# Two-layer modulated transformer with attention, dense FFN, convolution and routed experts

A Trainium2 kernel in Tile, and a series of changes to it. Each change is traced through the code, then its result is given.

The kernel keeps the residual rows in `x` and runs attention, a dense feed-forward, a convolution block and eight routed experts over them, splitting most matmul operands into high and low `F32R` parts. `sp` streams weights into the `raw` tiles of `raw1` (five slots) and `raw2` (three slots), and `take` hands the split weights out in order. `pe` accumulates into PSUM tiles of the four-deep pools `acc` and `pm`, while `act` and `dve` evacuate, normalise and split. `Unit` objects slip the modulation projections in between: `sum` into PSUM, `copy` to SBUF, `turn` back into the same PSUM tile, then `add` into `ada`. Tile derives the waits from the reads and writes of each tile, and a tile keeps its slot from its first write to its last access.

## The inputs

The reference program's inputs, by name, type and shape:

~~~text
x: float32 [1, 256, 1024]
c: float32 [1, 1024]
ctx: float32 [1, 256, 1024]
c_ctx: float32 [1024]
ada_w: float32 [2, 1024, 6144]
ada_b: float32 [2, 6144]
norm1_g: float32 [2, 1024]
norm2_g: float32 [2, 1024]
attn_w_in: float32 [1, 1024, 1536]
attn_w_out: float32 [1, 1024, 1024]
qnorm_a: float32 [1, 64]
knorm_a: float32 [1, 64]
qnorm_b: float32 [1, 64]
knorm_b: float32 [1, 64]
sink_b: float32 [1, 8]
ffn_w_gate: float32 [1, 1024, 2816]
ffn_w_up: float32 [1, 1024, 2816]
ffn_w_down: float32 [1, 2816, 1024]
conv_w_in: float32 [1, 1024, 3072]
conv_w: float32 [1, 3, 1024]
conv_w_out: float32 [1, 1024, 1024]
router_w: float32 [1, 1024, 8]
moe_w_gate: float32 [1, 8, 1024, 3584]
moe_w_up: float32 [1, 8, 1024, 3584]
moe_w_down: float32 [1, 8, 3584, 1024]
~~~

## The kernel

This version passes the check below. Parts that the changes do not touch are left out, as marked.

~~~python
from contextlib import ExitStack
import numpy as np
import concourse.bass as bass
import concourse.tile as tile
from concourse import mybir
F32 = mybir.dt.float32
F32R = mybir.dt.float32r
I32 = mybir.dt.int32
AF = mybir.ActivationFunctionType
OP = mybir.AluOpType
AX = mybir.AxisListType
D = 1024
KD = D // 128
S = 256
NT = S // 128
NE = 8
FC = 512
NFC = 3584 // FC
NG = 2816 // 256
EPS = 1e-6
NEG = -1e30
V_C, V_CC, V_N1, V_N2, V_AB, V_CW, V_R = 0, 1, (2, 4), (3, 5), (6, 12), 18, 21
C_TRI, C_M0, C_M1, C_IO, C_COS, C_SIN, C_NSIN, C_LT8, C_END = (0, 128, 256, 384, 512, 576, 640, 704, 768)
def trunk(ctx, tc, i, out, dbg=None):
# ... lines 25 to 27 left out
    def pool(name, bufs, space=None, side="left"):
        kw = {"space": space} if space else {"side": side}
        return tc.tile_pool(name=name, bufs=bufs, reuse_waits="tile", **kw)
    PS = bass.MemoryType.PSUM
# ... lines 32 to 35 left out
    def acc():
        return cur["acc"].tile([128, 512], F32, name="acc")
    def pm():
        return cur["pm"].tile([128, 512], F32, name="pm")
    def dump(name, ap):
        if name in dbg:
            sp.dma_start(dbg[name], ap)
    raws = [(raw1, 5)]
    turn = [0]
    def load(src, n=2048):
        order = [p for p, b in raws for _ in range(b)]
        p = order[turn[0] % len(order)]
        turn[0] += 1
        t = p.tile([128, 2048], F32, name="raw")
        sp.dma_start(t[:, :n], src)
        return t
    def parts(r, p):
        hi = p.tile([128, 1024], F32R, name="hi")
        lo = p.tile([128, 1024], F32R, name="lo")
        act.activation(hi, r, AF.Copy)
        dve.tensor_sub(lo, r, hi.bitcast(F32))
        return hi, lo
# ... lines 58 to 70 left out
    LEAD = 7
    FIRST = 4 + 3 * NG + 16
# ... lines 73 to 85 left out
    def take(lead=LEAD):
        feed(used[0] + lead)
        used[0] += 1
        return ready.pop(used[0] - 1)
    vec = const.tile([128, 29, 8], F32, name="vec")
    cid = const.tile([128, 130], F32, name="cid")
    cst = const.tile([128, C_END], F32, name="cst")
    x = const.tile([128, NT, D], F32, name="x")
    ident, sel = cid[:, 0:128], cid[:, 128:130]
    iota = cst[:, C_IO:C_IO + 128]
    epsd = const.tile([128, 1], F32, name="epsd")
    eps64 = const.tile([128, 1], F32, name="eps64")
    one = const.tile([128, 1], F32, name="one")
    spad = const.tile([128, KD, 32], F32, name="spad")
    ada = [const.tile([128, 6, KD, 2], F32, name=f"ada{l}") for l in range(2)]
    amod = {(l, n): const.tile([128, KD, 2], F32, name=f"amod{l}{n}") for l in range(2) for n in range(2)}
    def modulate(l, n, ks=slice(0, KD)):
        w = ks.stop - ks.start
        g = vec[:, (V_N1 if n == 0 else V_N2)[l], ks]
        r = 1 if l else 2
        dve.scalar_tensor_tensor(amod[l, n][:, ks, 0:r], ada[l][:, 3 * n + 1, ks, 0:r], 1.0,
                                 g[:, :, None].to_broadcast([128, w, r]), op0=OP.add, op1=OP.mult)
    pending = [(8 + 4 * (w - 2) + j, 0, w, j) for w in range(2, 6) for j in range(4)]
    pending += [(24 + 4 * w + j, 1, w, j) for w in range(6) for j in range(4)]
    def ada_sum(raw, ps):
        raw = raw.rearrange("p (k c) -> p k c", k=KD)
        for h in range(2):
            for q in range(4):
                kk = h * 4 + q
                pe.matmul(ps[q * 32:(q + 1) * 32, 0:256], spad[:, kk, :], raw[:, kk, :],
                          start=(h == 0), stop=(h == 1), tile_position=(0, q * 32))
    def ada_copy(ps):
        sb = small.tile([128, 256], F32, name="adasb")
        act.copy(sb, ps[:, 0:256])
        return sb
    def ada_turn(ps, sb):
        for m in range(2):
            pe.matmul(ps[:, 2 * m:2 * m + 2], sb[:, m * 128:(m + 1) * 128], sel, start=True, stop=True)
    def ada_add(ps, l, ws, k0):
        if len(ws) == 2:
            dst, bias = ada[l][:, ws[0]:ws[1] + 1, k0, :], vec[:, V_AB[l] + ws[0]:V_AB[l] + ws[1] + 1, k0]
        else:
            dst, bias = ada[l][:, ws[0], k0:k0 + 2, :], vec[:, V_AB[l] + ws[0], k0:k0 + 2]
        dve.tensor_add(dst, ps[:, 0:4].rearrange("p (m r) -> p m r", m=2), bias[:, :, None].to_broadcast([128, 2, 2]))
    class Unit:
        def __init__(self, n=0):
            self.idx, self.l, self.w, self.j = pending.pop(n)
            self.raw = load(i["ada_w"][self.idx])
        def sum(self, ps):
            self.ps = ps
            ada_sum(self.raw, ps)
        def copy(self):
            self.sb = ada_copy(self.ps)
        def turn(self):
            ada_turn(self.ps, self.sb)
        def finish(self):
            self.turn()
            self.add()
        def add(self):
            ada_add(self.ps, self.l, (self.w,), 2 * self.j)
            if self.j == 3 and self.w in (1, 4):
                modulate(self.l, (self.w - 1) // 3)
    quick = {}
    def ada_vector():
        idx, l, w, j = pending.pop(0)
        raw = load(i["ada_w"][idx]).rearrange("p (k c) -> p k c", k=KD)
        if j == 0:
            quick["a"] = ph.tile([128, 4, 256], F32, name="adav", bufs=1)
# ... lines 154 to 167 left out
    def gate_rows(l, w, hs=(0, 1), g=None):
        g = g or cur["gate"].tile([128, D], F32, name="g")
# ... lines 170 to 176 left out
    def root(st, ss):
        if ss.shape[1] == 2:
            dve.tensor_add(ss[:, 0:1], ss[:, 0:1], ss[:, 1:2])
        act.activation(st, ss[:, 0:1], AF.Sqrt, bias=epsd, scale=1.0 / D)
        dve.reciprocal(st, st)
    def halves(w):
        return [[p[:, 512 * h:512 * h + 512] for h in range(2)] for p in w]
    def mac(ps, hh, hl, wh, wl, first, last):
        for j, p in enumerate(ps):
            pe.matmul(p, hh, wh[j], start=first, stop=False)
        for j, p in enumerate(ps):
            pe.matmul(p, hh, wl[j], start=False, stop=False)
        for j, p in enumerate(ps):
            pe.matmul(p, hl, wh[j], start=False, stop=last)
# ... lines 191 to 195 left out
    xT = pX.enter_context(pool("xt", 1)).tile([128, KD, 512], F32, name="xT")
    vv = att.tile([128, 4, 256], F32, name="vv")
    rows = att.tile([128, 264], F32, name="rows")
    T1 = att.tile([128, NT, 4, 2, 32], F32, name="T1")
    T2 = att.tile([128, NT, 4, 2, 32], F32, name="T2")
    rq = att.tile([128, NT, 16], F32, name="rq")
    nsk = att.tile([128, 8], F32, name="nsk")
    gr = rows[:, 0:256].rearrange("p (g e c) -> p g e c", g=4, e=2)
    pH, pA, pA2, pP = ExitStack(), ExitStack(), ExitStack(), ExitStack()
    pa = pA.enter_context(pool("pa", 1, side="right"))
    hk = pH.enter_context(pool("hk", 1, side="right"))
    pa2 = pA2.enter_context(pool("pa2", 2))
    cur["acc"] = pP.enter_context(pool("accA", 6, PS))
    cur["pm"] = pP.enter_context(pool("pmA", 2, PS))
    hh = pa.tile([128, KD, S], F32R, name="hh")
    hl = pa.tile([128, KD, S], F32R, name="hl")
    qh_ = pa.tile([128, KD, 1024], F32R, name="qh_")
    ql_ = pa.tile([128, KD, 1024], F32R, name="ql_")
    class Row:
        pass
    def fetch(s, t):
        if s:
            r = pa2.tile([128, D], F32, name="xh")
            sp.dma_start(r, i["ctx"][t * 128:(t + 1) * 128, :])
            return r
        sp.dma_start(x[:, t], i["x"][t * 128:(t + 1) * 128, :])
        return x[:, t]
    def normed(src, s):
        dst = src if s else pa2.tile([128, D], F32, name="xh")
        ss = small.tile([128, 2], F32, name="ss")
# ... lines 226 to 229 left out
        st = small.tile([128, 1], F32, name="st")
# ... lines 231 to 233 left out
    def turned_rows(xh, s, t, g, ps):
        for k in range(4):
            kk = 4 * g + k
            pe.transpose(ps[:, k * 128:(k + 1) * 128], xh[:, kk * 128:(kk + 1) * 128], ident)
        dst = xT[:, 4 * g:4 * g + 4, s * 256 + t * 128:s * 256 + t * 128 + 128]
        (act.copy if t else dve.tensor_copy)(dst, ps.rearrange("p (k c) -> p k c", k=4))
    def modulated(k, s):
        c = slice(s * 256, (s + 1) * 256)
        full = pa2.tile([128, 256], F32, name="full")
        if s:
            dh, dl = (pa2.tile([128, 256], F32R, name=n, bufs=4) for n in ("ch", "cl"))
# ... lines 245 to 251 left out
    def w_in_parts(k, raw):
        kvh, kvl = (pa2.tile([128, 512], F32R, name=n, bufs=4) for n in ("kvh", "kvl"))
# ... lines 254 to 270 left out
    warm = small.tile([128, 1], F32, name="warm", bufs=1)
    act.activation(warm, epsd, AF.Sqrt)
    kvacc = [acc() for _ in range(2)]
    q0 = [acc() for _ in range(2)]
    kvacc += [acc() for _ in range(2)]
    hc, kv = {}, {}
    class Shift:
        def __init__(self, k, ps):
            self.k, self.ps = k, ps
            ada_sum(ada_raw[k], self.ps)
            self.sb = ada_copy(self.ps)
        def finish(self):
            ada_turn(self.ps, self.sb)
            ada_add(self.ps, 0, (0, 1), self.k)
            modulate(0, 0, slice(self.k, self.k + 1))
            modulated(self.k, 0)
# ... lines 287 to 294 left out
    def queries(ps, k, t, g=slice(0, 2)):
        c = slice(t * 128, (t + 1) * 128)
        w = [h[g] for h in halves((qh_[:, k], ql_[:, k]))]
        mac(ps, hh[:, k, c], hl[:, k, c], *w, k == 0, k == KD - 1)
    xh = [normed(src[0, t], 0) for t in range(NT)]
    step = Shift(0, kvacc[2])
    for g in range(2):
        for t in range(NT):
            turned_rows(xh[t], 0, t, g, pm())
        if g == 0:
            step.finish()
    kv[0] = w_in_parts(0, in_raw[0])
    step = Shift(1, kvacc[3])
    LAG = 2
    for k in range(KD):
# ... lines 310 to 319 left out
        if k == 0:
            src.update({(1, t): fetch(1, t) for t in range(NT)})
            step.finish()
        keys(k, 0)
        if k == KD - 1:
# ... lines 325 to 336 left out
        if k + 2 < KD:
            step.finish()
        if k >= LAG:
            keys(k - LAG, 3)
# ... lines 341 to 352 left out
    for k in range(KD - LAG, KD):
        for t in (2, 3):
            keys(k, t)
    pA2.close()
    def rope(dst, src, t, g, n, tmp):
        t1 = T1[:, t, g].rearrange("p g e c -> p g (e c)")
# ... lines 359 to 362 left out
        dve.tensor_add(dst, dst, tmp)
    pB = ExitStack()
    pb = pB.enter_context(pool("pb", 1))
    sqs = [hk.tile([128, 1024], F32, name="sq")] * 2
    qf = {(0, 1): xT[:, 4], (1, 0): xT[:, 6], (1, 1): xT[:, 7]}
    kTh = pb.tile([128, 4, 512], F32R, name="kTh")
    kTl = pb.tile([128, 4, 512], F32R, name="kTl")
    qT = {0: pb.tile([128, 16, 128], F32R, name="qT0")}
    class Keys:
        def __init__(self, s):
            self.s = s
            self.psum = kvacc[2 * s:2 * s + 2]
            self.sq = hk.tile([128, 2, 4, 64], F32, name="kj", bufs=2)
            for m in range(2):
                act.activation(self.sq[:, m].rearrange("p h c -> p (h c)"), self.psum[m][:, 0:256], AF.Square)
        def sums(self):
            self.ss = hk.tile([128, 8], F32, name="kss", bufs=2)
            dve.reduce_sum(self.ss, self.sq.rearrange("p m h c -> p (m h) c"), axis=AX.X)
            act.activation(self.ss, self.ss, AF.Sqrt, bias=epsd, scale=1.0 / 64)
        def values(self):
            for m in range(2):
                act.copy(vv[:, 2 - 2 * self.s + m], self.psum[m][:, 256:512])
        def heads(self):
            dve.reciprocal(self.ss, self.ss)
            kn = hk.tile([128, 2, 4, 64], F32, name="kn")
            tmp = hk.tile([128, 4, 64], F32, name="kt")
            for m in range(2):
                dve.tensor_mul(kn[:, m], self.psum[m][:, 0:256].rearrange("p (h c) -> p h c", c=64),
                               self.ss[:, 4 * m:4 * m + 4, None].to_broadcast([128, 4, 64]))
            two = lambda v: v.rearrange("p (g h) c -> p g h c", g=2)
            for m in range(2):
                if self.s:
# ... lines 395 to 411 left out
    def query_squares(srcs, t, g0=0):
        for g, src in enumerate(srcs, g0):
            act.activation(sqs[t][:, 512 * g:512 * g + 512], src, AF.Square)
    def query_sums(t, g):
        dve.reduce_sum(rq[:, t, 8 * g:8 * g + 8], sqs[t][:, 512 * g:512 * g + 512].rearrange("p (h c) -> p h c", c=64),
                       axis=AX.X)
    def query_root(t):
        act.activation(rq[:, t], rq[:, t], AF.Sqrt, bias=eps64, scale=1.0)
        dve.reciprocal(rq[:, t], rq[:, t])
    class Heads:
        def __init__(self, src, t, g):
            self.t, self.g = t, g
            self.src = src.rearrange("p (h c) -> p h c", c=64)
            self.qr = pb.tile([128, 8, 64], F32, name="qr")
            self.tmp = pb.tile([128, 8, 64], F32, name="qj")
            self.qs = pb.tile([128, 8, 2, 64], F32R, name="qs")
        def half(self, e):
            dve.tensor_mul(self.tmp[:, :, e * 32:(e + 1) * 32], self.src[:, :, (1 - e) * 32:(2 - e) * 32],
                           T2[:, self.t, self.g, e][:, None, :].to_broadcast([128, 8, 32]))
        def begin(self):
            t1 = T1[:, self.t, self.g].rearrange("p e c -> p (e c)")
            dve.tensor_mul(self.qr, self.src, t1[:, None, :].to_broadcast([128, 8, 64]))
            self.half(0)
        def add(self):
            self.half(1)
            dve.tensor_add(self.qr, self.qr, self.tmp)
        def high(self):
            act.copy(self.qs[:, :, 0], self.qr)
        def low(self):
            dve.tensor_sub(self.qs[:, :, 1], self.qr, self.qs[:, :, 0].bitcast(F32))
        def turn(self, a, ps):
            for j in range(4):
                pe.transpose(ps[:, j * 128:(j + 1) * 128],
                             self.qs[:, 4 * a + j].rearrange("p e c -> p (e c)").bitcast(F32), ident)
        def store(self, a, ps, copy):
            copy(qT[self.t][:, 8 * self.g + 4 * a:8 * self.g + 4 * a + 4], ps.rearrange("p (k c) -> p k c", k=4))
# ... lines 448 to 487 left out
    act.activation(warm, epsd, AF.Exp)
    pH.close()
    pA.close()
    pP.close()
    pP, pC, pD = ExitStack(), ExitStack(), ExitStack()
    ot = actx.enter_context(pool("ot", 1, side="right"))
    oTh, oTl = (ot.tile([128, KD, S], F32R, name=n) for n in ("oTh", "oTl"))
    cur["early"] = pD.enter_context(pool("early", 4, side="right"))
    pb2 = pC.enter_context(pool("pb2", 4, side="right"))
    qT[1] = pB.enter_context(pool("pb3", 1)).tile([128, 16, 128], F32R, name="qT1")
    cur["acc"] = ctx.enter_context(pool("acc", 4, PS))
    ptp = pP.enter_context(pool("pt", 2, PS))
    oop = pP.enter_context(pool("oo", 1, PS))
    cur["pm"] = pP.enter_context(pool("ad", 1, PS))
    mask = pb2.tile([128, NT, 128], F32R, name="mask", bufs=1)
    idr = pb2.tile([128, 128], F32R, name="idr", bufs=1)
    class Pair:
        oacc = {}
        def __init__(self, t, j):
            self.t, self.j, self.kv = t, j, j // 2
        def scores(self):
            self.banks = [acc() for _ in range(2)]
            t = self.t
            for e, ps in enumerate(self.banks):
# ... lines 512 to 517 left out
        def most(self):
            t, j = self.t, self.j
            self.mx = pb2.tile([128, 2], F32, name="mx")
# ... lines 521 to 523 left out
            if j >= 4:
                sk = nsk[:, 2 * j - 8:2 * j - 6]
                dve.tensor_tensor(self.mx, self.mx, sk, op=OP.min)
                self.ex = pb2.tile([128, 2], F32, name="ex")
                dve.tensor_sub(self.ex, self.mx, sk)
        def weights(self):
            t, j = self.t, self.j
            self.den = pb2.tile([128, 2], F32, name="den")
# ... lines 532 to 534 left out
            for e in range(2):
                p = pb2.tile([128, 512], F32, name="p", bufs=6)
# ... lines 537 to 539 left out
        def normalise(self):
            if self.j >= 4:
                dve.tensor_add(self.den, self.den, self.ex)
            dve.reciprocal(self.den, self.den)
            for e in range(2):
                dve.tensor_scalar(self.p[e], self.p[e], self.den[:, e:e + 1], None, op0=OP.mult)
        def turn(self):
            self.tp = [ptp.tile([128, 512], F32, name="pt") for _ in range(2)]
            for e in range(2):
                for kc in range(4):
                    pe.transpose(self.tp[e][:, kc * 128:(kc + 1) * 128], self.p[e][:, kc * 128:(kc + 1) * 128], ident)
        def turned(self):
            self.pts = [pb2.tile([128, 512], F32, name="pt") for _ in range(2)]
            for e in range(2):
                act.copy(self.pts[e], self.tp[e])
        def values(self):
            t, j = self.t, self.j
            if j % 4 == 0:
                Pair.oacc[t, j // 4] = oop.tile([128, 512], F32, name="oo")
            ob = Pair.oacc[t, j // 4]
            c = slice((j % 4) * 128, (j % 4) * 128 + 128)
            for kc in range(4):
                for e in range(2):
                    pe.matmul(ob[64 * e:64 * e + 64, c], vv[:, kc, self.kv * 64:self.kv * 64 + 64],
                              self.pts[e][:, kc * 128:(kc + 1) * 128], start=(kc == 0), stop=(kc == 3),
                              tile_position=(0, 64 * e))
        def finish(self):
            if self.j % 4 == 3:
                t, j = self.t, self.j
                ks, c = slice(j - 3, j + 1), slice(t * 128, (t + 1) * 128)
                v = Pair.oacc[t, j // 4].rearrange("p (k c) -> p k c", k=4)
                act.copy(oTh[:, ks, c], v)
                dve.tensor_sub(oTl[:, ks, c], v, oTh[:, ks, c].bitcast(F32))
    def out_step(t, ws, ks):
        c = slice(t * 128, (t + 1) * 128)
        for k in ks:
            mac(mix[t], oTh[:, k, c], oTl[:, k, c], *halves(ws[k]), k == 0, k == KD - 1)
    pairs = [Pair(t, j) for t in range(NT) for j in range(8)]
    NP = len(pairs)
    later = {0: (0, 1), 4: (1, 0), 8: (1, 1)}
    stored, units = [], []
    done = []
    for n in range(NP + 3):
        unit = Unit() if n < NP else None
        units.append(unit)
        new = n // 4 * 4 if n // 4 * 4 in later else None
        for f in stored:
            f()
        stored = []
        if n >= 4:
            pairs[n - 4].finish()
        for u in done:
            u.add()
        done = []
        if new == n:
            more = Heads(qf[later[n]], *later[n])
            if n:
                more.begin()
        if new is not None and n == new + 1:
            more.add()
        if new is not None and n == new + 2:
            more.low()
        if 2 <= n < NP + 2:
# ... lines 603 to 606 left out
        if unit:
            unit.sum(pm() if n > 1 else ptp.tile([128, 512], F32, name="pt"))
# ... lines 609 to 620 left out
        if n >= 3:
            pairs[n - 3].values()
        if new is not None and n == new + 1:
            more.high()
        if new is not None and n >= new + 2:
            a = n - new - 2
            ps = ptp.tile([128, 512], F32, name="pt")
            more.turn(a, ps)
            stored.append(lambda a=a, ps=ps, h=more: h.store(a, ps, act.copy))
        if unit and n:
            done = units[n - 1:] if n == 1 else [unit]
            for u in done:
                u.turn()
        if NP - 4 <= n < NP:
            feed(n - NP + 4)
        if n == NP:
            pB.close()
            pX.close()
            cur["gate"] = ctx.enter_context(pool("gbc", 1))
            cur["split"] = ctx.enter_context(pool("wsplit", 8))
            feed(7)
            mix = [[acc() for _ in range(2)] for _ in range(NT)]
            w_out = [take(0) for _ in range(KD)]
            out_step(0, w_out, range(4))
            g1 = gate_rows(0, 2, (0,))
        if n == NP + 1:
            feed(9)
            out_step(0, w_out, range(4, KD))
            gate_rows(0, 2, (1,), g1)
    pairs[-1].finish()
    pC.close()
    pP.close()
    cur["pm"] = ctx.enter_context(pool("pm", 4, PS))
    mp = ctx.enter_context(pool("mp", 1))
    mctx = ExitStack()
    mt = mctx.enter_context(pool("mt", 2))
    def add_rows(accs, g, t, h, ss):
        c = slice(512 * h, 512 * h + 512)
        tmp = mt.tile([128, 512], F32, name="rtmp")
        dve.tensor_mul(tmp, accs[t][h], g[:, c])
        dve.tensor_add(x[:, t, c], x[:, t, c], tmp)
        act.activation(tmp, x[:, t, c], AF.Square, accum_out=ss[:, h:h + 1])
    def first_rows(accs, g):
        ss = small.tile([128, 2], F32, name="ss")
        for h in range(2):
            add_rows(accs, g, 0, h, ss)
        return ss
    class Boundary:
        def __init__(self, accs, g, l, n, skip=0):
            self.accs, self.g, self.l, self.n = accs, g, l, n
            self.xs = mp.tile([128, NT, D], F32, name="xhat")
            self.units = [Unit(skip) for _ in range(4)]
        def scale(self, t, st):
            dve.tensor_scalar(self.xs[:, t, 0:512], x[:, t, 0:512], st, None, op0=OP.mult)
            act.activation(self.xs[:, t, 512:1024], x[:, t, 512:1024], AF.Copy, scale=st)
        def flip(self, t, g):
            for k in range(2):
                kk = 2 * g + k
                pe.transpose(self.turn[g][:, k, t * 128:(t + 1) * 128], self.xs[:, t, kk * 128:(kk + 1) * 128], ident)
        def hidden(self, kk, th, tl):
            ps = self.turn[kk // 2][:, kk % 2]
            a, b = amod[self.l, self.n][:, kk, 0:1], ada[self.l][:, 3 * self.n, kk, 0:1]
            full = mt.tile([128, S], F32, name="full")
            act.activation(th[:, kk], ps, AF.Identity, scale=a, bias=b)
            if kk % 2:
                act.activation(full, ps, AF.Identity, scale=a, bias=b)
            else:
                dve.tensor_scalar(full, ps, a, b, op0=OP.mult, op1=OP.add)
            dve.tensor_sub(tl[:, kk], full, th[:, kk].bitcast(F32))
        def middle(self, ss0):
            u = self.units
            ss1 = small.tile([128, 2], F32, name="ss")
            st0, st1 = (small.tile([128, 1], F32, name="st") for _ in range(2))
            root(st0, ss0)
            self.scale(0, st0)
            add_rows(self.accs, self.g, 1, 0, ss1)
            u[0].sum(acc())
            u[0].copy()
            add_rows(self.accs, self.g, 1, 1, ss1)
            u[1].sum(acc())
            u[1].copy()
            self.turn = [pm().rearrange("p (k c) -> p k c", k=2) for _ in range(4)]
            for g in range(4):
                self.flip(0, g)
            u[0].turn()
            u[2].sum(acc())
            u[1].turn()
            root(st1, ss1)
            self.scale(1, st1)
            u[0].add()
            u[1].add()
            u[2].copy()
        def next(self):
            th = ph.tile([128, KD, S], F32R, name="th", bufs=1)
            tl = ph.tile([128, KD, S], F32R, name="tl", bufs=1)
            for g in range(4):
                self.flip(1, g)
                self.hidden(2 * g, th, tl)
                self.hidden(2 * g + 1, th, tl)
                if g == 0:
                    self.units[2].turn()
                    self.units[2].add()
            ws = [take(LEAD - n) for n in range(4)]
            ps = [acc()[:, 0:S] for _ in range(4)]
            for k in range(KD):
                c = slice(k * 128, (k + 1) * 128)
                for p, (hi, lo) in zip(ps, ws):
                    pe.matmul(p, hi[:, c], th[:, k], start=(k == 0), stop=False)
                    pe.matmul(p, lo[:, c], th[:, k], start=False, stop=False)
                    pe.matmul(p, hi[:, c], tl[:, k], start=False, stop=(k == KD - 1))
            self.units[3].sum(pm())
            self.units[3].copy()
            return th, tl, ps[0:2], ps[2:4]
    def dense(ps, th, tl):
# ... lines 735 to 742 left out
    def two(v):
        hi = ph.tile([128, 512], F32R, name="yh")
        lo = ph.tile([128, 512], F32R, name="yl")
        act.copy(hi, v)
        dve.tensor_sub(lo, v, hi.bitcast(F32))
        return hi, lo
    def project(accs, y, first):
        for s in range(2):
            w = halves(take())
            for t in range(NT):
                c = slice(s * S + t * 128, s * S + (t + 1) * 128)
                mac(accs[t], y[0][:, c], y[1][:, c], *w, first and s == 0, False)
    def project_rows(accs, ws, y, t):
        for s in range(2):
            c = slice(s * S + t * 128, s * S + (t + 1) * 128)
            mac(accs[t], y[0][:, c], y[1][:, c], *halves(ws[s]), False, s == 1)
    step = Boundary(mix, g1, 0, 1)
    ss = first_rows(mix, g1)
    feed(11)
    out_step(1, w_out, range(KD))
    step.middle(ss)
    pD.close()
    actx.close()
    ph = mctx.enter_context(pool("ph", 2))
    th, tl, *first = step.next()
    dump("x1", x)
    raw2 = ctx.enter_context(pool("raw2", 3, side="right"))
    raws.append((raw2, 3))
    ffn = [[acc() for _ in range(2)] for _ in range(NT)]
    prev = None
    def columns(v):
        return [(slice(n * S, (n + 1) * S), p) for n, p in enumerate(v)] if type(v) is list else [(slice(0, 2 * S), v)]
    for g in range(NG):
# ... lines 776 to 779 left out
        if g == 1:
            step.units[3].finish()
        if g in (4, 8):
            ada_vector_turn()
        if g == 1:
            gate = gate_rows(0, 5)
        sg = ph.tile([128, 512], F32, name="sg")
        hd = ph.tile([128, 512], F32, name="hd")
# ... lines 788 to 795 left out
    act.activation(warm, epsd, AF.Sqrt)
    ws = [take(5), take(4)]
    step = Boundary(ffn, gate, 1, 0, 1)
    project_rows(ffn, ws, prev, 0)
    ss = first_rows(ffn, gate)
    project_rows(ffn, ws, prev, 1)
    step.middle(ss)
    th, tl, *first = step.next()
    dump("x2", x)
    extra[FIRST + 5] = lambda: mp.tile([128, NT, D], F32, name="xhat").rearrange("p t d -> p (t d)")
    m1 = ctx.enter_context(pool("m1", 1, side="right"))
    am, bm, rw = amod[1, 1], ada[1][:, 3], vec[:, V_R:V_R + 8, :]
    rp = m1.tile([128, KD, NE], F32, name="rp")
    br = m1.tile([128, NE], F32, name="br")
    lg = m1.tile([128, NT, NE], F32, name="lg")
    over = m1.tile([128, 1], I32, name="over")
    tri = m1.tile([128, 128], F32R, name="tri")
    ones = m1.tile([128, 128], F32R, name="ones")
    dve.tensor_copy(tri, cst[:, C_TRI:C_TRI + 128])
    dve.tensor_scalar(ones, cst[:, C_TRI:C_TRI + 128], 0.0, 1.0, op0=OP.mult, op1=OP.add)
    zp = [ph.tile([128, 2, S + 2], F32, name=f"zp{n}", bufs=1) for n in range(2)]
    for z in zp:
        dve.memset(z[:, :, 0:1], 0.0)
        dve.memset(z[:, :, S + 1:S + 2], 0.0)
    mix = [[acc() for _ in range(2)] for _ in range(NT)]
    prev = None
    for j in range(4):
# ... lines 823 to 827 left out
        cs = ph.tile([128, 2, S], F32, name="sg")
# ... lines 829 to 834 left out
        cv = ph.tile([128, 2, S], F32, name="hd")
# ... lines 836 to 852 left out
        if j == 0:
            step.units[3].finish()
            ada_vector()
        if j in (1, 2):
            ada_vector()
        if j == 2:
            dve.tensor_mul(rp, rw, am[:, :, 0:1].to_broadcast([128, KD, NE]))
            ps = pm()
            for k in range(KD):
                pe.matmul(ps[:, 0:NE], bm[:, k, 0:1].to_broadcast([128, 128]), rw[:, k], start=(k == 0),
                          stop=(k == KD - 1))
            dve.tensor_copy(br, ps[:, 0:NE])
            units = [Unit() for _ in range(2)]
    ws = [take(6), take(5)]
    rs = const.tile([128, NT], F32, name="rs")
    flat = [pm().rearrange("p (k c) -> p k c", k=2) for _ in range(4)]
    hT = ph.tile([128, KD, S], F32, name="th", bufs=1)
    sl = m1.tile([128, NT, NE], F32R, name="sl")
    pos = m1.tile([128, NT, NE], F32, name="pos")
    lt8 = cst[:, C_LT8:C_LT8 + 64].rearrange("p (a b) -> p a b", a=8)
    def flip_rows(t, g, copy):
        c = slice(t * 128, (t + 1) * 128)
        for k in range(2):
            kk = 2 * g + k
            pe.transpose(flat[g][:, k, c], x[:, t, kk * 128:(kk + 1) * 128], ident)
        copy(hT[:, 2 * g:2 * g + 2, c], flat[g][:, :, c])
    def logits(t, ks):
        for k in ks:
            pe.matmul(pl[:, t * 8:t * 8 + 8], hT[:, k, t * 128:(t + 1) * 128], rp[:, k], start=(k == 0),
                      stop=(k == KD - 1))
    def choose(t):
        dve.scalar_tensor_tensor(lg[:, t], pl[:, t * 8:t * 8 + 8], rs[:, t:t + 1], br, op0=OP.mult, op1=OP.add)
        gt = m1.tile([128, 8, 8], F32, name="gt")
        eq = m1.tile([128, 8, 8], F32, name="eq")
        rank = m1.tile([128, NE], F32, name="rank")
        lj = lg[:, t, None, :].to_broadcast([128, 8, 8])
        li = lg[:, t, :, None].to_broadcast([128, 8, 8])
        dve.tensor_tensor(eq, lj, li, op=OP.is_equal)
        dve.tensor_tensor(gt, lj, li, op=OP.is_gt)
        dve.tensor_mul(eq, eq, lt8)
        dve.tensor_add(gt, gt, eq)
        dve.reduce_sum(rank, gt, axis=AX.X)
        dve.tensor_scalar(sl[:, t], rank, 1.5, None, op0=OP.is_lt)
    project_rows(mix, ws, prev, 0)
    ss = first_rows(mix, gate)
    project_rows(mix, ws, prev, 1)
    pl = acc()
    root(rs[:, 0:1], ss)
    for g in range(4):
        flip_rows(0, g, act.copy)
    ss = small.tile([128, 2], F32, name="ss")
    add_rows(mix, gate, 1, 0, ss)
    logits(0, range(KD))
    add_rows(mix, gate, 1, 1, ss)
    for g in range(2):
        flip_rows(1, g, act.copy)
    units[0].sum(acc())
    choose(0)
    for g in range(2, 4):
        flip_rows(1, g, dve.tensor_copy if g % 2 else act.copy)
    logits(1, range(KD))
    root(rs[:, 1:2], ss)
    units[1].sum(acc())
    choose(1)
    for u in units:
        u.copy()
    slf = sl.rearrange("p t e -> p (t e)")
    pp = acc()
    pe.matmul(pp[:, 0:16], tri, slf, start=True, stop=False)
    pe.matmul(pp[:, 8:16], ones, sl[:, 0], start=False, stop=True)
    dve.scalar_tensor_tensor(pos.rearrange("p t e -> p (t e)"), pp[:, 0:16], 1.0, slf.bitcast(F32), op0=OP.add,
                             op1=OP.mult)
    mctx.close()
    me = ctx.enter_context(pool("me", 2))
    late = ExitStack()
    lp = late.enter_context(pool("late", 1))
    for n in range(2):
        extra[FIRST + 10 + n] = lambda n=n: lp.tile([128, 2048], F32, name=f"late{n}")
    gts = m1.tile([128, NT, NE], F32, name="gts")
    def gates():
        mx = m1.tile([128, NT], F32, name="mx")
        sm = m1.tile([128, NT], F32, name="sm")
        n = pm()
        pe.matmul(n[:, 0:8], ones, sl[:, 0], start=True, stop=False)
        pe.matmul(n[:, 0:8], ones, sl[:, 1], start=False, stop=True)
        dve.reduce_max(mx, lg, axis=AX.X)
        dve.tensor_sub(gts, lg, mx[:, :, None].to_broadcast([128, NT, NE]))
        act.activation(gts, gts, AF.Exp)
        dve.tensor_mul(gts, gts, sl.bitcast(F32))
        dve.reduce_sum(sm, gts, axis=AX.X)
        dve.reciprocal(sm, sm)
        dve.tensor_mul(gts, gts, sm[:, :, None].to_broadcast([128, NT, NE]))
        most = m1.tile([128, 1], F32, name="most")
        dve.reduce_max(most, n[:, 0:8], axis=AX.X)
        dve.tensor_scalar(over, most, 128.5, None, op0=OP.is_gt)
        for u in units:
            u.finish()
        dump("lg", lg)
        dump("gts", gts)
        dump("pos", pos)
    class Expert:
        pass
    def choice(E, e, scaled):
        name, n = ("os", 1) if scaled else ("oh", 2)
        c = me.tile([128, NT, 128], F32, name=name, bufs=n)
        for t in range(NT):
# ... lines 959 to 963 left out
    def gather(E, e, ks):
        if ks[0] == 0:
            E.eh = me.tile([128, KD, 128], F32R, name="eh")
            E.el = me.tile([128, KD, 128], F32R, name="el")
# ... lines 968 to 972 left out
    def gathered(E, e, ks, quick=False):
        h = me.tile([128, 512], F32, name="y", bufs=1)[:, 0:128 * len(ks)].rearrange("p (k c) -> p k c", c=128)
# ... lines 975 to 979 left out
        ks = slice(ks[0], ks[-1] + 1)
        if not quick:
            act.copy(E.eh[:, ks], h)
        dve.tensor_sub(E.el[:, ks], h, E.eh[:, ks].bitcast(F32))
        if ks.stop == KD:
            choice(E, e, False)
    def slots(E, e):
        E.ps = pm()
        for t in range(NT):
            pe.transpose(E.ps[:, t * 128:(t + 1) * 128], E.oh[:, t], ident)
        for t in range(NT):
            pe.matmul(E.ps[:, S:S + 1], E.oh[:, t], gts[:, t, e:e + 1], start=(t == 0), stop=(t == NT - 1))
    def slotted(E):
        E.ohT = me.tile([128, S], F32R, name="ohT", bufs=3)
        E.gs = me.tile([128, 1], F32, name="gs")
        act.copy(E.ohT, E.ps[:, 0:S])
        act.copy(E.gs, E.ps[:, S:S + 1])
    def flip(C):
        C.ps = pm()
        for k in range(4):
            pe.transpose(C.ps[:, k * 128:(k + 1) * 128], C.hd[:, k * 128:(k + 1) * 128], ident)
    def turned(C):
        C.dh = me.tile([128, 512], F32R, name="dh", bufs=1)
        C.dl = me.tile([128, 512], F32R, name="dl", bufs=1)
        act.copy(C.dh, C.ps)
        dve.tensor_sub(C.dl, C.ps, C.dh.bitcast(F32))
    def hidden_part(C):
        sg = me.tile([128, 512], F32, name="sg", bufs=1)
        act.activation(sg, C.g, AF.Silu)
        C.hd = me.tile([128, 512], F32, name="hd", bufs=1)
        dve.tensor_mul(C.hd, C.u, sg)
    def output(E, q):
        if "y" not in cur:
            late.close()
            cur["y"] = ctx.enter_context(pool("ys", 4))
        y = me.tile([128, 512], F32, name="y", bufs=1)
        yh = cur["y"].tile([128, 512], F32R, name="yh")
        yl = cur["y"].tile([128, 512], F32R, name="yl")
        dve.scalar_tensor_tensor(y, E.accs[q], E.gs, g2[:, 512 * q:512 * q + 512], op0=OP.mult, op1=OP.mult)
        act.copy(yh, y)
        dve.tensor_sub(yl, y, yh.bitcast(F32))
        E.ys[q] = (yh, yl)
    def scatter(pair, q, t):
        ps = pair[-1].ps = pm()
        for n, E in enumerate(pair):
            for m, y in enumerate(E.ys[q]):
                pe.matmul(ps, E.ohT[:, t * 128:(t + 1) * 128], y, start=(n + m == 0),
                          stop=(n + 1 == len(pair) and m == 1))
    def scattered(pair, q, t):
        c = slice(512 * q, 512 * q + 512)
        if "macc" not in cur:
            cur["macc"] = mp.tile([128, NT, D], F32, name="xhat")
        macc = cur["macc"]
        dve.tensor_add(macc[:, t, c], (x if pair[0] is experts[0] else macc)[:, t, c], pair[-1].ps)
    hooks = {}
    def hook(n, p, f, *a):
        hooks.setdefault((n, p), []).append((f, a))
    def run(n, p):
        for f, a in hooks.pop((n, p), []):
            f(*a)
    experts = [Expert() for _ in range(NE)]
    for e, E in enumerate(experts):
        E.ys = [None, None]
        n = e * NFC
        if e:
# ... lines 1045 to 1064 left out
    g2 = cur["gate"].tile([128, D], F32, name="g")
# ... lines 1066 to 1070 left out
    for n in range(len(chunks)):
        e, c = chunks[n]
        E = experts[e]
        if c == 0:
            E.accs = [acc(), acc()]
        C = Expert()
        C.g, C.u = pm(), pm()
# ... lines 1078 to 1090 left out
        for p in range(8, 12):
# ... lines 1092 to 1094 left out
            if last:
# ... lines 1096 to 1098 left out
                r = last.c * 4 + s
                mac(last.E.accs, last.dh[:, k], last.dl[:, k], *halves(w), r == 0, r == 4 * NFC - 1)
        C.E, C.c = E, c
        last = C
# ... lines 1103 to 1105 left out
    def end(E, q, t, first):
        for m, y in enumerate(E.ys[q]):
            pe.matmul(ends[q, t], E.ohT[:, t * 128:(t + 1) * 128], y, start=first and m == 0, stop=not first and m == 1)
    macc = cur["macc"]
    for q, t in ends:
        end(experts[-2], q, t, True)
    w = [halves(take(3)) for _ in range(4)]
    for q in range(2):
        for s in range(4):
            k = slice(s * 128, (s + 1) * 128)
            mac(E.accs[q:q + 1], last.dh[:, k], last.dl[:, k], w[s][0][q:q + 1], w[s][1][q:q + 1], False, s == 3)
    output(E, 0)
    for t in range(NT):
        end(E, 0, t, False)
    y = me.tile([128, 512], F32, name="sg", bufs=1)
    dve.scalar_tensor_tensor(y, E.accs[1], E.gs, g2[:, 512:1024], op0=OP.mult, op1=OP.mult)
    for t in range(NT):
        pe.matmul(ends[1, t], E.ohT[:, t * 128:(t + 1) * 128].bitcast(F32), y, start=False, stop=True)
    for q, t in ends:
        c = slice(512 * q, 512 * q + 512)
        dve.tensor_add(macc[:, t, c], macc[:, t, c], ends[q, t])
        sp.dma_start(out[t * 128:(t + 1) * 128, c], macc[:, t, c])
    manual.close()
    flag = nc.values_load(over[0:1, 0:1], min_val=0, max_val=1)
    with tc.If(flag > 0):
        spill(tc, i, out, load, pm, acc, me, m1, x, macc, rs, am, bm, pos, gts, g2, iota, ident)
def spill(tc, i, out, load, pm, acc, me, m1, x, macc, rs, am, bm, pos, gts, g2, iota, ident):
    nc = tc.nc
    pe, act, dve, sp = nc.tensor, nc.scalar, nc.vector, nc.sync
    p2 = m1.tile([128, NT, NE], F32, name="p2")
    dve.tensor_scalar(p2, pos, 128.0, None, op0=OP.subtract)
    for e in range(NE):
        oh = me.tile([128, NT, 128], F32, name="oh")
        os = me.tile([128, NT, 128], F32, name="os", bufs=1)
# ... lines 1140 to 1142 left out
        h = me.tile([128, KD, 128], F32, name="eh")
        for g in range(2):
# ... lines 1145 to 1150 left out
            for k in range(4):
                kk = 4 * g + k
                dve.tensor_scalar(h[:, kk], ps[:, k * 128:(k + 1) * 128], am[:, kk, 0:1], bm[:, kk, 0:1],
                                  op0=OP.mult, op1=OP.add)
        accs = [acc(), acc()]
        for c in range(NFC):
            pg, pu = pm(), pm()
# ... lines 1158 to 1163 left out
            sg = me.tile([128, 512], F32, name="sg", bufs=1)
            act.activation(sg, pg, AF.Silu)
            hd = me.tile([128, 512], F32, name="hd", bufs=1)
# ... lines 1167 to 1170 left out
            dT = me.tile([128, 512], F32, name="y", bufs=1)
            act.copy(dT, ps)
            for half in range(2):
                w = load(i["moe_d"][e, c, half])
                for s in range(2):
                    n = c * 4 + 2 * half + s
                    k = slice((2 * half + s) * 128, (2 * half + s + 1) * 128)
                    for q in range(2):
                        pe.matmul(accs[q], dT[:, k], w[:, s * 1024 + 512 * q:s * 1024 + 512 * q + 512],
                                  start=(n == 0), stop=(n == 4 * NFC - 1))
        ohT = me.tile([128, 512], F32, name="sg", bufs=1)
# ... lines 1182 to 1185 left out
        for q in range(2):
            c = slice(512 * q, 512 * q + 512)
            y = me.tile([128, 512], F32, name="y", bufs=1)
            dve.tensor_mul(y, accs[q], g2[:, c])
            for t in range(NT):
                ps = pm()
                pe.matmul(ps, ohT[:, t * 128:(t + 1) * 128], y, start=True, stop=True)
                dve.scalar_tensor_tensor(macc[:, t, c], ps, gts[:, t, e:e + 1], macc[:, t, c], op0=OP.mult,
                                         op1=OP.add)
    for t in range(NT):
        sp.dma_start(out[t * 128:(t + 1) * 128, :], macc[:, t])
def constants():
    c = np.zeros((128, C_END), np.float32)
# ... lines 1199 to 1218 left out
def layout(x, c, ctx, c_ctx, ada_w, ada_b, norm1_g, norm2_g, attn_w_in, attn_w_out, qnorm_a, knorm_a, qnorm_b,
           knorm_b, sink_b, ffn_w_gate, ffn_w_up, ffn_w_down, conv_w_in, conv_w, conv_w_out, router_w, moe_w_gate,
           moe_w_up, moe_w_down):
    A = np.ascontiguousarray
    def col(v):
        return np.asarray(v).reshape(-1, KD, 128).transpose(2, 0, 1)
# ... lines 1225 to 1233 left out
    a["x"] = A(np.asarray(x)[0])
    a["ctx"] = A(np.asarray(ctx)[0])
    aw = np.asarray(ada_w).reshape(2, KD, 128, 6, D)
    units = [np.concatenate([aw[0, :, :, w, k * 128:(k + 1) * 128] for w in range(2)], axis=2) for k in range(KD)]
    for l in range(2):
        for w in range(2 if l == 0 else 0, 6):
            units += [aw[l, :, :, w, j * 256:(j + 1) * 256] for j in range(4)]
    a["ada_w"] = A(np.stack(units).transpose(0, 2, 1, 3)).reshape(48, 128, 2048)
    heads = lambda o, n: (o + 64 * np.arange(n)[:, None] + de[None, :]).reshape(-1)
    order = np.concatenate([heads(0, 8), heads(768, 8), heads(512, 2), heads(1280, 2),
                            640 + np.arange(128), 1408 + np.arange(128)])
    a["w_in"] = A(np.asarray(attn_w_in)[0][:, order]).reshape(KD, 128, 1536)
    tall = lambda w: A(np.asarray(w).reshape(-1, 2, 128, D).transpose(0, 2, 1, 3)).reshape(-1, 128, 2048)
    wide = lambda w: A(np.asarray(w).reshape(KD, 128, -1, 2, 128).transpose(2, 1, 3, 0, 4)).reshape(-1, 128, 2048)
    a["w_out"] = tall(attn_w_out[0])
    a["ffn_g"], a["ffn_u"], a["ffn_d"] = wide(ffn_w_gate[0]), wide(ffn_w_up[0]), tall(ffn_w_down[0])
# ... lines 1250 to 1257 left out
def kernel(**inputs):
# ... lines 1259 to 1262 left out
    ins = {n[3:-5]: nc.dram_tensor(n, a.shape, mybir.dt.from_np(a.dtype), kind="ExternalInput").ap()
           for n, a in arrays.items()}
    out = nc.dram_tensor("out_0_dram", (S, D), F32, kind="ExternalOutput").ap()
    with tile.TileContext(nc) as tc, ExitStack() as ctx:
        trunk(ctx, tc, ins, out)
    r = run_bass_kernel_spmd(nc, [arrays], core_ids=[0])
    return r.results[0]["out_0_dram"].reshape(1, S, D)
~~~

## The check

Each version is built for the chip and then run in the instruction-level simulator with its race detector on. The run must end, and the outputs must be finite and agree with the reference within bounds. A version can fail by a data race (a PSUM bank conflict among them), a semaphore race, a deadlock, NaN or inf, wrong values, a read of memory that it has not written, or a refusal by the build. The simulator fills memory that was never written with NaN and refuses most reads of bytes that still belong to an earlier tile. Tile gives a tile its slot at its first write; tiles of one tag take their slots in the order in which the code first writes them, while other ready work may be reordered; a deadlock over slots is found when the kernel is built.

## Change 1, to the kernel above

~~~diff
--- before.py
+++ after.py
@@ -893,11 +893,18 @@
         dve.tensor_add(gt, gt, eq)
         dve.reduce_sum(rank, gt, axis=AX.X)
         dve.tensor_scalar(sl[:, t], rank, 1.5, None, op0=OP.is_lt)
+    for u in units[0:1]:
+        u.sum(pm())
     project_rows(mix, ws, prev, 0)
+    for u in units[0:1]:
+        u.copy()
     ss = first_rows(mix, gate)
     project_rows(mix, ws, prev, 1)
+    for u in units[0:1]:
+        u.finish()
     pl = acc()
     root(rs[:, 0:1], ss)
+    flat = [pm().rearrange("p (k c) -> p k c", k=2) for _ in range(4)]
     for g in range(4):
         flip_rows(0, g, act.copy)
     ss = small.tile([128, 2], F32, name="ss")
@@ -906,7 +913,6 @@
     add_rows(mix, gate, 1, 1, ss)
     for g in range(2):
         flip_rows(1, g, act.copy)
-    units[0].sum(acc())
     choose(0)
     for g in range(2, 4):
         flip_rows(1, g, dve.tensor_copy if g % 2 else act.copy)
@@ -914,8 +920,7 @@
     root(rs[:, 1:2], ss)
     units[1].sum(acc())
     choose(1)
-    for u in units:
-        u.copy()
+    units[1].copy()
     slf = sl.rearrange("p t e -> p (t e)")
     pp = acc()
     pe.matmul(pp[:, 0:16], tri, slf, start=True, stop=False)
@@ -945,8 +950,7 @@
         most = m1.tile([128, 1], F32, name="most")
         dve.reduce_max(most, n[:, 0:8], axis=AX.X)
         dve.tensor_scalar(over, most, 128.5, None, op0=OP.is_gt)
-        for u in units:
-            u.finish()
+        units[1].finish()
         dump("lg", lg)
         dump("gts", gts)
         dump("pos", pos)
~~~

The change moves the sum, copy and finish of units[0] around the row projections, puts its sum in a pm tile, and requests the four flat tiles again afterwards. Two things are to be checked: whether units[0].ps and the second flat tiles all get pm slots although the first flat tiles are never written, and whether units[0].finish() at its new place gives ada the value its later readers need.

`u.sum(pm())` first writes `units[0].ps`; `u.copy()` reads it after the first projection, and `u.finish()` turns into it and adds from it after the second. All of these stand before the second `flat = [...]`, and `gates` now finishes only `units[1]`, whose sum went to `acc()`. The pm tile thus ends before `flip_rows(0, 0, ...)`, and its slot returns, leaving four slots for four `flat` tiles. The first `flat` list is rebound before any `flip_rows` call; a slot is given at a first write, so those tiles hold none. The `n = pm()` of `gates` follows the last copies out of `flat`.

`copy` puts the sums into `adasb` before `turn` overwrites `ps[:, 0:4]`, and Tile keeps that order because both touch `ps`. `ada_add` writes turned sum plus bias to the slice given by `l`, `w` and `j`, and `pending.pop(n)` hands each such entry out once. No older value of that slice is wanted, and later readers are ordered behind this write. `units[1]` still finishes in `gates`.

Verdict: it passes the check.

Result: the version passed the check.

## Change 2, on top of change 1

~~~diff
--- before.py
+++ after.py
@@ -865,7 +865,6 @@
             units = [Unit() for _ in range(2)]
     ws = [take(6), take(5)]
     rs = const.tile([128, NT], F32, name="rs")
-    flat = [pm().rearrange("p (k c) -> p k c", k=2) for _ in range(4)]
     hT = ph.tile([128, KD, S], F32, name="th", bufs=1)
     sl = m1.tile([128, NT, NE], F32R, name="sl")
     pos = m1.tile([128, NT, NE], F32, name="pos")
@@ -950,7 +949,8 @@
         most = m1.tile([128, 1], F32, name="most")
         dve.reduce_max(most, n[:, 0:8], axis=AX.X)
         dve.tensor_scalar(over, most, 128.5, None, op0=OP.is_gt)
-        units[1].finish()
+        for u in units:
+            u.finish()
         dump("lg", lg)
         dump("gts", gts)
         dump("pos", pos)
~~~

The change deletes the first request for flat and makes gates call finish on both units, so units[0] is finished a second time. Two things are to be checked: whether the four flat tiles can all get pm slots while units[0].ps is still used by the finish in gates, and whether the second turn and add of units[0] leave ada with the same values.

pm has four slots. `u.sum(pm())` gives one to `units[0].ps`, and the loop in `gates` now runs `turn` and `add` on that tile again, so it stays allocated until then. `flip_rows(0, g, act.copy)` for g = 0, 1, 2 fills the other three with `flat[0]` to `flat[2]`. Each of those is written again by `flip_rows(1, g, ...)`, so none ends earlier. The first transpose into `flat[3]` asks for a fifth slot.

All four holders need `pe` work written after that transpose: three need `flip_rows(1, g, ...)` and one needs the second `turn`. `tc.manual_schedule()` makes `pe` issue its instructions in the order in which the kernel wrote them. The blocked transpose waits for a slot whose release waits behind it.

The second finish itself would be harmless: `self.sb` is unchanged, and `ada_add` overwrites its slice with equal values. The circle is closed by the slots and the written order of `pe`, five live pm tiles against four. `units[1].sum(acc())` stands behind it too, so `units[1].raw` keeps its load slot.

Verdict: it deadlocks.

Result: the version deadlocked.

~~~text
DeadlockException: Deadlock detected!
Tile raw_5633 (needed by I-5634, InstDMACopy from kernel.py::50) is waiting for a slot of tag 'raw' (without tag= or offset=, a tile's tag is its name) of pool 'raw1' (bufs=5); all of that tag's slots are held by raw_5052, raw_5502, raw_5518, raw_5562, raw_5584.
Tile pm_5344 (needed by I-5354, InstMatmult from kernel.py::876) is waiting for a slot of tag 'pm' (without tag= or offset=, a tile's tag is its name) of pool 'pm' (bufs=4); all of that tag's slots are held by pm_5290, pm_5341, pm_5342, pm_5343.
If the tiles on a line above must be live at the same time, raise bufs= for their tag or give some of them another tag.
  line 1270, in kernel: with tile.TileContext(nc) as tc, ExitStack() as ctx:
~~~

## Change 3, to the kernel above

~~~diff
--- before.py
+++ after.py
@@ -691,9 +691,9 @@
             u = self.units
             ss1 = small.tile([128, 2], F32, name="ss")
             st0, st1 = (small.tile([128, 1], F32, name="st") for _ in range(2))
+            add_rows(self.accs, self.g, 1, 0, ss1)
             root(st0, ss0)
             self.scale(0, st0)
-            add_rows(self.accs, self.g, 1, 0, ss1)
             u[0].sum(acc())
             u[0].copy()
             add_rows(self.accs, self.g, 1, 1, ss1)
@@ -802,7 +802,6 @@
     step.middle(ss)
     th, tl, *first = step.next()
     dump("x2", x)
-    extra[FIRST + 5] = lambda: mp.tile([128, NT, D], F32, name="xhat").rearrange("p t d -> p (t d)")
     m1 = ctx.enter_context(pool("m1", 1, side="right"))
     am, bm, rw = amod[1, 1], ada[1][:, 3], vec[:, V_R:V_R + 8, :]
     rp = m1.tile([128, KD, NE], F32, name="rp")
~~~

The change moves the first add_rows call of Boundary.middle ahead of root(st0, ss0) and self.scale(0, st0), and removes the extra xhat buffer for the load at FIRST + 5. Two things are to be checked: whether that load and those after it get raw or raw2 slots without a circular wait, and whether the moved add_rows touches nothing that root and scale of row tile 0 use.

`FIRST` is 4 + 3 · 11 + 16 = 53, so the dropped entry served load 58, which now takes its tile from `load`: five slots of `raw1` or three of `raw2`. The slots are held by earlier loads, read by `parts`, by `ada_sum` or by `ada_vector`, and each call reads one load only. `take` consumes in order through `ready.pop(used[0] - 1)`. The raws of `units` are read aside from that order, yet no `take` stands between `ws = [take(6), take(5)]` and `units[1].sum(acc())`. Their release needs no load after those fed for `ws`, and those find slots beside the two raws, so no circle forms.

The moved `add_rows` reads `accs[1][0]` and `g`, updates `x[:, 1, 0:512]`, and writes `rtmp` and `ss1[:, 0:1]`. `root(st0, ss0)` and `scale(0, st0)` use `ss0`, `st0`, `x[:, 0]` and `xs[:, 0]`: nothing is shared. `ss0` and `ss1` are now live together. `small` allows that, because `u[1].copy()` already precedes `u[0].turn()`, which keeps two `adasb` tiles of the same pool default alive. The matmuls into `accs[1]` were written before `middle`.

Verdict: it passes the check.

Result: the version passed the check.

## Change 4, to the kernel above

~~~diff
--- before.py
+++ after.py
@@ -865,7 +865,6 @@
             units = [Unit() for _ in range(2)]
     ws = [take(6), take(5)]
     rs = const.tile([128, NT], F32, name="rs")
-    flat = [pm().rearrange("p (k c) -> p k c", k=2) for _ in range(4)]
     hT = ph.tile([128, KD, S], F32, name="th", bufs=1)
     sl = m1.tile([128, NT, NE], F32R, name="sl")
     pos = m1.tile([128, NT, NE], F32, name="pos")
@@ -893,11 +892,14 @@
         dve.tensor_add(gt, gt, eq)
         dve.reduce_sum(rank, gt, axis=AX.X)
         dve.tensor_scalar(sl[:, t], rank, 1.5, None, op0=OP.is_lt)
+    units[0].sum(pm())
     project_rows(mix, ws, prev, 0)
     ss = first_rows(mix, gate)
+    units[0].copy()
     project_rows(mix, ws, prev, 1)
     pl = acc()
     root(rs[:, 0:1], ss)
+    flat = [pm().rearrange("p (k c) -> p k c", k=2) for _ in range(4)]
     for g in range(4):
         flip_rows(0, g, act.copy)
     ss = small.tile([128, 2], F32, name="ss")
@@ -906,7 +908,6 @@
     add_rows(mix, gate, 1, 1, ss)
     for g in range(2):
         flip_rows(1, g, act.copy)
-    units[0].sum(acc())
     choose(0)
     for g in range(2, 4):
         flip_rows(1, g, dve.tensor_copy if g % 2 else act.copy)
~~~

The change moves the sum of units[0] into a pm tile before the projections, adds an early copy of it, and requests flat after root, leaving the later copy and finish loops over units. Two things are to be checked: whether units[0].ps and all four flat tiles can get pm slots given its uses up to gates, and whether the second copy reads units[0].ps with its sums intact.

`units[0].sum(pm())` takes one of pm's four slots. That tile is `units[0].ps` to the end: the early `copy`, the `u.copy()` loop after `choose(1)`, and the `turn` and `add` in `gates` all use it. Then `flip_rows(0, g, act.copy)` writes `flat[0]`, `flat[1]` and `flat[2]` into the other three slots, and each is written again by `flip_rows(1, g, ...)`. The first transpose into `flat[3]` finds four holders in four slots.

Each holder ends only after a `pe` instruction written later than that transpose: the `flip_rows(1, g, ...)` transposes for three, `units[0].turn()` for the fourth. `tc.manual_schedule()` makes `pe` issue its instructions in the order in which the kernel wrote them. So the transpose waits for a release that stands behind it on its own engine. `units[1].sum(acc())` is behind it too, and `units[1].raw` keeps its load slot.

The second copy would read intact sums, since `turn`, the only overwrite of `ps[:, 0:4]`, comes in `gates`. The slots, five tiles against four, stop the build.

Verdict: it deadlocks.

Result: the version deadlocked.

~~~text
DeadlockException: Deadlock detected!
Tile raw_5632 (needed by I-5633, InstDMACopy from kernel.py::50) is waiting for a slot of tag 'raw' (without tag= or offset=, a tile's tag is its name) of pool 'raw1' (bufs=5); all of that tag's slots are held by raw_5052, raw_5501, raw_5517, raw_5561, raw_5583.
Tile pm_5341 (needed by I-5351, InstMatmult from kernel.py::876) is waiting for a slot of tag 'pm' (without tag= or offset=, a tile's tag is its name) of pool 'pm' (bufs=4); all of that tag's slots are held by pm_5290, pm_5338, pm_5339, pm_5340.
If the tiles on a line above must be live at the same time, raise bufs= for their tag or give some of them another tag.
  line 1267, in kernel: with tile.TileContext(nc) as tc, ExitStack() as ctx:
~~~
